# A change to a kernel

A Trainium2 kernel in raw Bass. Each change is traced through the code before it is run; then its result is given, and at the end why.

## The inputs

From the reference program:

~~~python
D_MODEL = 2048
BATCH = 1
SEQ = 512
DEPTH = 1
DEC_BATCH = 1
DEC_SEQ = 64
PAST_LEN = 256
CHUNK = 64
N_META = 16
EPS = 1e-6
MLSTM_H = 8
MLSTM_DH = 128
MLSTM_W = MLSTM_H * MLSTM_DH
HGRN_H = 4
HGRN_DK = 128
HGRN_DV = 128
HGRN_W = HGRN_H * HGRN_DV
RWKV_H = 8
RWKV_DH = 64
RWKV_W = RWKV_H * RWKV_DH
RWKV_RANK_W = 64
RWKV_RANK_A = 64
RWKV_GN_EPS = 64e-5
N_BRANCH = 3
A_SIZES = (MLSTM_W, MLSTM_W, MLSTM_W, MLSTM_H, MLSTM_H, MLSTM_W, MLSTM_W)
B_SIZES = (HGRN_H * HGRN_DK, HGRN_H * HGRN_DK, HGRN_W, HGRN_W)
C_SIZES = (RWKV_W, RWKV_W, RWKV_W, RWKV_RANK_W, RWKV_RANK_A, RWKV_W)
G_SIZES = (D_MODEL,) * N_BRANCH
A_COLS = sum(A_SIZES)
B_COLS = sum(B_SIZES)
C_COLS = sum(C_SIZES)
G_COLS = sum(G_SIZES)
N_IN = A_COLS + B_COLS + C_COLS + G_COLS
kernel_name = 'hybrid_mlstm_hgrn2_rwkv7_stream_step'
~~~

The reference program's inputs, by name, type and shape:

~~~text
x_prompt: float32 [1, 512, 2048]
x_sample: float32 [1, 64, 2048]
state_mlstm_C: float32 [1, 1, 8, 128, 128]
state_mlstm_n: float32 [1, 1, 8, 128]
state_mlstm_m: float32 [1, 1, 8]
state_hgrn_S: float32 [1, 1, 4, 128, 128]
state_rwkv_S: float32 [1, 1, 8, 64, 64]
cache_rwkv_shift: float32 [1, 1, 1, 2176]
meta_tokens: float32 [16, 2048]
norm_pre: float32 [1, 2048]
norm_post: float32 [1, 2048]
w_in: float32 [1, 2048, 15504]
mlstm_b_i: float32 [1, 8]
mlstm_b_f: float32 [1, 8]
mlstm_norm: float32 [1, 1024]
hgrn_lb_logits: float32 [1, 512]
hgrn_norm: float32 [1, 512]
rwkv_mu: float32 [1, 2176]
rwkv_w0: float32 [1, 512]
rwkv_w_up: float32 [1, 64, 512]
rwkv_a0: float32 [1, 512]
rwkv_a_up: float32 [1, 64, 512]
rwkv_k_k: float32 [1, 512]
rwkv_k_a: float32 [1, 512]
rwkv_r_k: float32 [1, 512]
rwkv_gn_g: float32 [1, 512]
rwkv_gn_b: float32 [1, 512]
w_proj_a: float32 [1, 1024, 2048]
w_proj_b: float32 [1, 512, 2048]
w_proj_c: float32 [1, 512, 2048]
w_out: float32 [1, 2048, 2048]
~~~

## The kernel

This version passes the check below. Parts that the changes do not touch are left out, as marked.

~~~python
from contextlib import ExitStack
import numpy as np
import concourse.bass as bass
from concourse import mybir
F32 = mybir.dt.float32
F32R = mybir.dt.float32r
ALU = mybir.AluOpType
ACT = mybir.ActivationFunctionType
AX = mybir.AxisListType
P = 128
D = 2048
KT = D // P
NS, NM, NP = 64, 16, 512
T = NS + NM + NP
# ... lines 15 to 21 left out
C0 = NS + NM
NCH = 5
START = [0] + [C0 + P * c for c in range(4)]
LEN = [C0] + [P] * 4
# ... lines 26 to 30 left out
LEVELS = 7
# ... lines 32 to 44 left out
def level_mask(lv):
    s, t = np.arange(P)[:, None], np.arange(P)[None]
    return ((t >> (lv + 1)) == (s >> (lv + 1))) & ((t >> lv) & 1 == 1) & ((s >> lv) & 1 == 0)
def firsts(lv):
    return np.array([j for j in range(P) if not (j >> lv) & 1])
def seconds(lv):
    return np.array([j for j in range(P) if (j >> lv) & 1])
def constants():
    s, t = np.arange(P)[:, None], np.arange(P)[None]
    apart = (s < NS) == (t < NS)
    live = apart & (s < C0) & (t < C0)
    full = {"ident": np.eye(P), "blocks": s // 64 == t // 64}
# ... lines 57 to 63 stand in the diff
    }
    at = {}
    for group in (full, masks):
        cols = 0
        for name, a in group.items():
            at[name] = (cols, cols + a.shape[1])
            cols += a.shape[1]
    return [np.concatenate(list(g.values()), 1).astype(np.float32) for g in (full, masks)], at
(FULL, MASKS), CONST_AT = constants()
# ... lines 73 to 80 left out
        self.base, self.per, self.i, self.j = base, per, i, j
# ... lines 82 to 100 left out
class Steps:
    def __init__(self, sem, names):
        self.sem, self.names, self.next = sem, names.split(), 0
        assert len(set(self.names)) == len(self.names)
    def after(self, i, step):
        return self.sem, i * len(self.names) + (self.names.index(step) + 1)
    def done(self, instruction, step):
        assert self.names[self.next % len(self.names)] == step, step
        self.next += 1
        return instruction.then_inc(self.sem, 1)
STEPS = {
# ... lines 112 to 120 left out
    "mlstm_vector": """
        scalars head_m n0 v_rows v_weighted decay_args probs state1 state2 state3 state4 states inside
        num den_size stats den den_inv aggr den_inv2 h_var gate1 gate2 gate3 gate h_scale h_unit n_out y""",
    "mlstm_scalar": """
        k_rows decays h_log h_rstd state_out""",
    "mlstm_tensor": """
        k_turned v_turned m_everywhere scores updates inside carried h_turned states_turned""",
    "mlstm_pool": """
        masked""",
    "rwkv_vector": """
        vectors negated streams_apart ranks1 a log_decay log_sums log_decay_sums k_step k kk_raw
        k_factor k_new r_step r bonus_terms end_decays rh kk_floor v_step v kk b kkh bh kh bE kE state0
        bonus z_step z bu0 bu1 uk0 uk1 yb0 yb1 yk0 yk1 low0 inv0 w1 z1 low1 inv1 low2 inv2 z2 low3 inv3
        gate low4 inv4 low5 inv5 low6 inv6 tv u0 state1 u1 state2 u2 state3 u3 state4 u4 state5
        y_centred y_unit y_affine y_bonus y""",
    "rwkv_scalar": """
        rank_exps decay_exps kk_squares kk_log kk_rsqrt kk_rows v_rows bE_rows kE_rows z_exp t0_0 t0_1
        t1_0 t1_1 t2_0 t2_1 t3_0 t3_1 t4_0 t4_1 t5_0 t5_1 t6_0 t6_1 tk out0 out1 out2 out3 out4
        y_squares y_log y_rstd state_out""",
    "rwkv_tensor": """
        ranks kk_lengths bonus_sums kk_turned v_turned bE_turned kE_turned bu_ uk_ yb_ yk_ uk_v turned0_0 turned0_1 au1 du1 au2 turned1_0 turned1_1 du2 au3 turned2_0 turned2_1
        du3 au4 turned3_0 turned3_1 du4 au5 turned4_0 turned4_1 du5 au6 turned5_0 turned5_1 du6
        turned6_0 turned6_1 solved u_carried0 y_part0 state_part0 u_carried1 state_part1 y_part1
        u_carried2 state_part2 y_part2 u_carried3 state_part3 y_part3 u_carried4 state_part4 y_part4
        y_sums states_turned y_square_sums""",
# ... lines 146 to 161 stand in the diff
    "norm_rows_scalar": """
        n_rows""",
    "shift_vector": """
        columns""",
# ... lines 166 to 188 left out
def build(nc, x_all, w_stream, full_in, masks_in, vecs_in, low_in, c0_in, hgrn_s0, rwkv_s0, norm_post,
          y_prompt, y_sample, c_p, n_p, m_p, hs_p, rs_p, sh_p, c_s, n_s, m_s, hs_s, rs_s, sh_s):
    ctx = ExitStack()
    with ctx:
        def sb(name, cols, dt=F32, rows=P):
            return ctx.enter_context(nc.sbuf_tensor(name, [rows, cols], dt))
        def sem(name):
            return ctx.enter_context(nc.semaphore(name))
        def steps(name):
            return Steps(sem(name), STEPS[name])
# ... lines 199 to 204 left out
        masks = sb("masks", MASKS.shape[1], mybir.dt.bfloat16)
# ... lines 206 to 217 left out
        eends, bend = sb("rwkv_end_decays", 8), sb("hgrn_end_decays", 8)
        bss = sb("o_sums", 10)[:, :].rearrange("p (a b) -> p a b", a=2)
# ... lines 220 to 225 left out
        bra, brb = br
# ... lines 227 to 246 left out
        def halves(bank, n=HALF):
# ... lines 248 to 252 left out
        def shift_in(act, f, n, dst, tile_done, evac_done):
# ... lines 254 to 257 left out
            return f(split2(dst[:, C0 + 2:T + 2]), prompt_part(src), ACT.Copy).then_inc(evac_done, 1)
        w_here = [sem(f"weights_loaded{k}") for k in range(2)]
        hi_done, lo_done = sem("weights_hi_done"), sem("weights_lo_done")
        tile_done, evac_done = sem("tile_product_done"), sem("tile_evacuated")
        consts_here, masks_here, vecs_here = sem("constants_loaded"), sem("masks_loaded"), sem("vectors_loaded")
        gates_out = [sem(f"gate_rows_stored{b}") for b in range(2)]
        y_out = sem("branch_rows_stored")
        x_here = [sem(f"x_rows_loaded{t}") for t in range(5)]
        x_sums, x_means, x_rstd = sem("x_sums_done"), sem("x_means_done"), sem("x_rstd_done")
        x_scaled = sem("x_rows_scaled")
        early_hi, early_lo = sem("first_blocks_hi_done"), sem("first_blocks_lo_done")
        x_turned, x_hi, x_lo = sem("x_turned"), sem("x_hi_done"), sem("x_lo_done")
        cv = Carver()
# ... lines 271 to 283 left out
        cv = Carver()
# ... lines 285 to 293 left out
        cv = Carver(6 * T)
# ... lines 295 to 311 left out
        cv = Carver()
# ... lines 313 to 322 left out
        kkT, bET, kET, vT = (cv(5 * 128, 5, 128) for _ in range(4))
        RST = cv(7 * 64, 7, 64)
        r_in = pk_all[:, 0:4, :].rearrange("p a b -> p (a b)")
        cv = Carver(x1)
# ... lines 327 to 338 left out
        cv = Carver(x2)
        DD1 = cv(1280, 10, 128)
        DDT = cv(1280, 10, 128)
        assert cv.at <= x3
        cv = Carver(x2)
        yc, ysq, yv = cv(T), cv(T), cv(T)
        pv = pk[:, 0:PAIR_VECS + 4]
# ... lines 346 to 352 stand in the diff
        BST = cv(7 * 128, 7, 128)
        on = PT[0]
        lbv = cv(8)
        bjunk = EE[:, 0:P]
        hgrn_end = cv.at
        cv = Carver(n_scr - KT * KEPT)
# ... lines 359 to 362 left out
        cv = Carver()
        gin = cv(6 * KEPT, 2, 3, KEPT)
        gs = cv(3 * KEPT, 3, KEPT)
        mz = [cv(KEPT) for _ in range(3)]
        assert cv.at <= n_scr - KT * KEPT
        cv = Carver()
# ... lines 369 to 374 left out
        ROW_TILES = [(t, p, m, a, b) for t, (p, m, (a, b)) in enumerate((p, m, ab) for p in range(2) for m, ab in enumerate(OUT_ROWS[p]))]
        def given_rows(a, b):
            cuts = [(lo, hi, x_all[lo + at:hi + at, :]) for lo, hi, at in ((a, min(b, NS), 0), (max(a, NS), b, NM)) if lo < hi]
            return [(lo - a, hi - a, src) for lo, hi, src in cuts]
        def wanted_rows(a, b):
            cuts = [(lo, hi, to) for lo, hi, to in ((a, min(b, NS), y_sample), (max(a, NS), b, y_prompt)) if lo < hi]
            return [(lo - a, hi - a, to[lo:hi, :] if to is y_sample else to[lo - NS:hi - NS, :]) for lo, hi, to in cuts]
        squares = pk_all[:, 4:8, :].rearrange("p a b -> p (a b)")[:, 0:5 * KT].rearrange("p (t n) -> p t n", t=5)
        state_in, rwkv_in, hgrn_in, states_out = sem("mlstm_state_loaded"), sem("rwkv_state_loaded"), sem("hgrn_state_loaded"), sem("states_stored")
# ... lines 384 to 390 stand in the diff
        USED_AT = [sum(m not in (7, 11, KT - 1) for m in range(k + 1)) for k in range(KT)]
        USED_PER_PAIR = USED_AT[KT - 1]
        out_sums = [sem(f"y_sums_done{p}") for p in range(2)]
        out_means = [sem(f"y_means_done{p}") for p in range(2)]
        out_rstd = [sem(f"y_rstd_done{p}") for p in range(2)]
        rows_done, stored = sem("y_rows_done"), sem("y_rows_stored")
        res_here = [sem(f"residual_loaded{k}") for k in range(5)]
        S0 = {k: steps(k) for k in ("setup_vector", "setup_scalar", "setup_tensor", "setup_pool")}
        A_ = {k: steps(k) for k in ("mlstm_vector", "mlstm_scalar", "mlstm_tensor", "mlstm_pool")}
        C_ = {k: steps(k) for k in ("rwkv_vector", "rwkv_scalar", "rwkv_tensor", "rwkv_pool")}
        B_ = {k: steps(k) for k in ("hgrn_vector", "hgrn_scalar", "hgrn_tensor")}
        A2 = {k: steps(k) for k in ("norm_rows_tensor", "norm_rows_scalar")}
        E_ = {k: steps(k) for k in ("shift_vector", "shift_tensor", "shift_scalar")}
        P_ = {k: steps(k) for k in ("merge_vector", "merge_scalar", "merge_tensor")}
        OUT_ = [{k: steps(f"{name}_{k}") for k in ("vector", "scalar", "tensor")} for name in ("out", "again")]
# ... lines 406 to 409 left out
        def _(sp):
# ... lines 411 to 418 left out
            sp.dma_start(masks[:, :], masks_in).then_inc(masks_here, 16)
# ... lines 420 to 436 left out
            with looped(sp, 0, NH_A) as i:
                for j in range(A_TILES):
# ... lines 439 to 442 left out
                    if j >= 5:
                        g = j - 5
                        row = sp.snap(i * A_GATES + g)
                        sp.wait_ge(evac_done, n + 1)
# ... lines 447 to 455 left out
            with looped(sp, 0, NP_C) as i:
                for j in range(C_TILES):
# ... lines 458 to 464 left out
                    if j >= 4:
                        g = j - 4
                        row = sp.snap(i * C_GATES + (NH_A * A_GATES + g))
                        sp.wait_ge(evac_done, n + 1)
# ... lines 469 to 480 left out
            with looped(sp, 0, NH_B) as i:
                for j in range(B_TILES):
                    n = Num(B_AT, B_TILES, i, j)
                    if j == 0:
                        sp.dma_start(BST[:, 0, :], hgrn_s0[bass.ds(i, 1)].rearrange("a v k -> (a v) k")).then_inc(hgrn_in, 16)
                    next_load(n)
                    if j >= 4:
                        g = j - 4
                        row = sp.snap(i * B_GATES + (NH_A * A_GATES + NP_C * C_GATES + g))
                        sp.wait_ge(evac_done, n + 1)
                        sp.dma_start(graw[bass.ds(row, 1)].rearrange("a p t -> (a p) t"), gbuf[g % 2][:, 0:KEPT]).then_inc(gates_out[g % 2], 16)
                sp.wait_ge(*B_["hgrn_vector"].after(i, "states"))
                sp.dma_start(hs_p[bass.ds(i, 1)].rearrange("a v k -> (a v) k"), BST[:, 5, :]).then_inc(states_out, 16)
                sp.dma_start(hs_s[bass.ds(i, 1)].rearrange("a v k -> (a v) k"), BST[:, 6, :]).then_inc(states_out, 16)
# ... lines 495 to 564 left out
        def _(pe):
            mm = nc.tensor.matmul
            turn = nc.tensor.transpose
            def product(n, stages=None, first=False, unevacuated=0, cols=FULL_COLS, in_pieces=False):
# ... lines 569 to 572 left out
                if not first:
                    pe.wait_ge(evac_done, n - (1 + unevacuated))
# ... lines 575 to 616 left out
            pt, vt, at = S0["setup_tensor"], S0["setup_vector"], S0["setup_scalar"]
# ... lines 618 to 621 left out
            pe.wait_ge(*vt.after(0, "ends"))
            pt.done(mm(brb[:, 0:56], ones8[:, :], ME[0:8, :, :].rearrange("p a b -> p (a b)"), start=True, stop=True), "ends_everywhere")
            pt, vt, at, gt = (A_[k] for k in ("mlstm_tensor", "mlstm_vector", "mlstm_scalar", "mlstm_pool"))
            with looped(pe, 0, NH_A) as i:
                def N(j):
                    return Num(A_AT, A_TILES, i, j)
                def turn_kv():
                    pe.wait_ge(evac_done, N(1) + 1)
# ... lines 630 to 637 left out
                def scores():
                    pe.wait_ge(*at.after(i, "k_rows"))
                    pe.wait_ge(*vt.after(i, "head_m"))
                    mm(bra[:, 0:SPLIT], ones8[:, :], DM[0:8, 0:SPLIT], start=True, stop=True)
                    pt.done(mm(bra[:, 512:512 + T - SPLIT], ones8[:, :], DM[0:8, SPLIT:T], start=True, stop=True), "m_everywhere")
                    pe.wait_ge(*vt.after(i, "v_rows"))
                    pe.wait_ge(evac_done, N(2) + 1)
                    for c in range(NCH):
                        tok = slice(START[c], START[c] + LEN[c])
                        last = mm(brb[0:LEN[c], P * c:P * c + LEN[c]], ak[:, tok], aq[:, tok], start=True, stop=True)
                    pt.done(last, "scores")
                def values():
                    pe.wait_ge(*vt.after(i, "decay_args"))
                    pe.wait_ge(*vt.after(i, "v_weighted"))
                    pe.wait_ge(*at.after(i, "k_rows"))
# ... lines 653 to 658 left out
                    pe.wait_ge(*vt.after(i, "probs"))
# ... lines 660 to 663 left out
                def carried():
                    pe.wait_ge(*vt.after(i, "states"))
# ... lines 666 to 669 left out
                def turn_h():
                    pe.wait_ge(*vt.after(i, "h_unit"))
# ... lines 672 to 691 left out
                pe.wait_ge(*vt.after(i, "y"))
                pe.wait_ge(*at.after(i, "state_out"))
            A2["norm_rows_tensor"].done(turn(bra[0:16, 0:P], nout[:, :, :].rearrange("p a b -> p (a b)"), ident), "n_turned")
            pt, vt, at, gt = (C_[k] for k in ("rwkv_tensor", "rwkv_vector", "rwkv_scalar", "rwkv_pool"))
            with looped(pe, 0, NP_C) as i:
                def N(j):
                    return Num(C_AT, C_TILES, i, j)
# ... lines 699 to 712 left out
                def bonus():
                    pe.wait_ge(*vt.after(i, "bonus_terms"))
# ... lines 715 to 722 left out
                def turn_to_rows(src, bank, step, ready):
                    pe.wait_ge(*vt.after(i, ready))
# ... lines 725 to 727 left out
                def pairs(lhs, rhs, step, free):
                    if step == "bu_":
                        pe.wait_ge(*vt.after(i, "kE"))
# ... lines 731 to 741 left out
                def level_a_d(lv):
                    pe.wait_ge(*vt.after(i, f"inv{lv - 1}"))
                    if lv == 1:
                        pe.wait_ge(*vt.after(i, "w1"))
                        pe.wait_ge(*at.after(i, "t0_1"))
                    pe.sem_inc(joins_begun, 1)
# ... lines 748 to 753 left out
                def level_d_a_d(lv):
                    pe.wait_ge(*vt.after(i, f"low{lv}"))
                    if lv > 1:
                        pe.wait_ge(*at.after(i, f"t{lv - 1}_1"))
                    pe.sem_inc(joins_begun, 1)
# ... lines 759 to 764 left out
                def turn_level(lv, h):
# ... lines 766 to 769 left out
                    pe.wait_ge(*vt.after(i, f"inv{lv}"))
# ... lines 771 to 774 left out
                def w1():
                    pe.wait_ge(*vt.after(i, "yk0"))
                    pe.wait_ge(*at.after(i, "v_rows"))
# ... lines 778 to 791 left out
                def from_state(c):
                    pe.wait_ge(*vt.after(i, "tv" if c == 0 else f"state{c}"))
# ... lines 794 to 799 left out
                def to_state(c):
# ... lines 801 to 822 left out
                    pe.wait_ge(*vt.after(i, f"u{c}"))
# ... lines 824 to 830 left out
                def means():
                    pe.wait_ge(*vt.after(i, "state5"))
# ... lines 833 to 841 left out
                def turn_states():
                    pe.wait_ge(*vt.after(i, "y_centred"))
# ... lines 844 to 860 left out
                for name, lhs, rhs in (("bu", bh, kkh), ("uk", kh, kkh), ("yb", bh, rh), ("yk", kh, rh)):
                    block += 3
                    plan.append((block, lambda name=name, lhs=lhs, rhs=rhs, free=free: pairs(lhs, rhs, f"{name}_", free)))
                    free = (vt.after(i, name + "1"),)
# ... lines 865 to 867 left out
                for lv in range(1, LEVELS):
# ... lines 869 to 875 left out
                for c in range(NCH):
# ... lines 877 to 881 left out
            pt, vt, at = (B_[k] for k in ("hgrn_tensor", "hgrn_vector", "hgrn_scalar"))
            with looped(pe, 0, NH_B) as i:
                def N(j):
                    return Num(B_AT, B_TILES, i, j)
                def turn_rows(src, bank, step):
# ... lines 887 to 908 stand in the diff
                    for c in range(1, NCH):
                        last = mm(bra[:, P * c + P:P * c + 2 * P], khtok[:, c, :], vbtok[:, c, :], start=True, stop=True)
                    last = mm(bra[:, P:2 * P], khtok[NS:C0, 0, :], vbtok[NS:C0, 0, :], start=True, stop=True)
                    pt.done(last, "updates")
                def outputs():
# ... lines 914 to 922 stand in the diff
                    for c in (1, 2, 3, 4, 0):
                        o = psum_col(c)
                        n = P if c else NS
                        last = turn(bra[:, o:o + n], on[0:n, c, :], ident[0:n, 0:n])
                    pt.done(last, "o_turned")
                def turn_k():
                    pe.wait_ge(*vt.after(i, "khat"))
                    turn_rows(khat, bra, "k_turned")
                def turn_v():
                    pe.wait_ge(evac_done, N(2) + 1)
                    pe.wait_ge(*at.after(i, "k_rows"))
                    turn_rows(bv, bra, "v_turned")
# ... lines 935 to 945 stand in the diff
            pt, vt, at = P_["merge_tensor"], P_["merge_vector"], P_["merge_scalar"]
            banks3 = [acc[0], acc[1], bra]
            RANGES = [range(0, 8), range(8, 12), range(12, 16)]
            with looped(pe, 0, KT // 2) as i:
                for j in range(2):
# ... lines 951 to 953 left out
                    for b in range(3):
                        if j:
                            pe.wait_ge(*vt.after(i, f"part{b}_0"))
                        elif b == 2:
                            pe.wait_ge(*vt.after(i, "part0_0"))
                        ks = RANGES[b]
                        for k in ks:
                            if j == 0:
                                pe.wait_ge(y_split, k + 1)
                            w = slice(P * k, P * k + P)
# ... lines 964 to 973 left out
                pe.wait_ge(*vt.after(i, "part1_1"))
            def turn_out(p, i, j):
                pe.wait_ge(evac_done, Num(OUT_AT + KT * p, 2, i, j) + (1 - KT))
# ... lines 977 to 997 left out
        def _(act):
# ... lines 999 to 1008 left out
            def plain(n, dst):
                f(split2(dst[:, 0:KEPT]), source(n), ACT.Copy).then_inc(evac_done, 1)
# ... lines 1011 to 1015 left out
            def in_order(n, dst, scale=1.0, meta=True):
                act.wait_ge(tile_done, n + 1)
                placed(dst, acc[SLOT_OF(n)], ACT.Copy, meta=meta, scale=scale).then_inc(evac_done, 1)
# ... lines 1019 to 1022 left out
            for t in range(5):
# ... lines 1024 to 1027 left out
                f(x_junk[0:r, :], xt[0:r, t, :], ACT.Square, accum_out=small[0:r, t:t + 1]).then_inc(x_sums, 1)
# ... lines 1029 to 1040 left out
            placed(XF[0:8, :], acc[0], ACT.Copy, rows=slice(32, 40)).then_inc(evac_done, 1)
# ... lines 1042 to 1064 left out
            with looped(act, 0, NH_A) as i:
                def N(j):
                    return Num(A_AT, A_TILES, i, j)
# ... lines 1068 to 1074 left out
                act.wait_ge(*G.after(i, "k_turned"))
# ... lines 1076 to 1078 left out
                f(split2(aeo[:, 0:KEPT]), source(N(3)), ACT.Exp, scale=-1.0).then_inc(evac_done, 1)
# ... lines 1080 to 1085 left out
                f(split2(aez[:, 0:KEPT]), src, ACT.Exp, scale=-1.0).then_inc(evac_done, 1)
# ... lines 1087 to 1108 left out
            with looped(act, 0, NP_C) as i:
                def N(j):
                    return Num(C_AT, C_TILES, i, j)
# ... lines 1112 to 1142 left out
                def rows_of(dst, bank, after, step):
                    act.wait_ge(*G.after(i, after))
                    S.done(f(dst[:, :, :].rearrange("p a b -> p (a b)"), bank[:, 0:5 * P], ACT.Copy), step)
# ... lines 1146 to 1153 left out
                def other_side(lv):
                    dst = DDT if lv else DD1
                    for h in range(2):
                        act.wait_ge(*G.after(i, f"turned{lv}_{h}"))
# ... lines 1158 to 1193 left out
            with looped(act, 0, NH_B) as i:
                def N(j):
                    return Num(B_AT, B_TILES, i, j)
                act.wait_ge(*V.after(i, "logit0"))
                S.done(f(lbv[:, 2:3], lbv[:, 1:2], ACT.Exp), "soft")
                act.wait_ge(tile_done, N(0) + 1)
                placed(bef, acc[SLOT_OF(N(0))], ACT.Exp, scale=-1.0)
                placed(bep, acc[SLOT_OF(N(0))], ACT.Exp).then_inc(evac_done, 1)
                split_hi(N(2))
                act.wait_ge(*V.after(i, "f"))
                S.done(f(AL, bef, ACT.Ln), "log_f")
                in_order(N(1), bq, meta=False)
                split_hi(N(3))
                act.wait_ge(*V.after(i, "log_sums"))
                S.done(f(qhat, AL, ACT.Exp), "decay_exp")
                act.wait_ge(*V.after(i, "end_args"))
                S.done(f(khat, khat, ACT.Exp), "end_exp")
                def level_exp(lv):
                    act.wait_ge(*V.after(i, f"args{lv}"))
                    S.done(f(EE, EE, ACT.Exp), f"exp{lv}")
                def rows_of(dst, after, step):
                    act.wait_ge(*G.after(i, after))
# ... lines 1216 to 1238 stand in the diff
                act.wait_ge(*S.after(i, "o_log"))
                S.done(f(bss[:, 1, :], bss[:, 1, :], ACT.Exp, scale=-0.5), "o_rstd")
                act.wait_ge(gates_out[0], i * 16 + 16 * (NH_A * 2 + NP_C * 2))
                plain(N(4), gbuf[0][:, :])
# ... lines 1243 to 1278 left out
            def evacuate(p, n, j):
                act.wait_ge(tile_done, n + 1)
                a, b = OUT_COLS[p]
                f(zt[j][:, 0:b - a], acc[SLOT_OF(n)][:, 0:b - a], ACT.Copy).then_inc(evac_done, 1)
# ... lines 1283 to 1306 left out
        def _(dve):
            v = nc.vector
            def split_lo(m):
                s = SLOT_OF(m)
                dve.wait_ge(hi_done, m + 1)
                v.tensor_tensor(wlo[:, s, :], wraw[:, s, :], whi[:, s, :].bitcast(F32), ALU.subtract).then_inc(lo_done, 1)
# ... lines 1313 to 1341 left out
            dve.wait_ge(evac_done, 1)
# ... lines 1343 to 1347 left out
            S.done(v.scalar_tensor_tensor(out=LF[0:8, :], in0=XF[0:8, :], scalar=0.0, in1=AB[0:8, :], op0=ALU.min, op1=ALU.subtract), "log_f")
            dve.wait_ge(*S.after(0, "log_f"))
# ... lines 1350 to 1366 left out
            dve.wait_ge(evac_done, 2)
# ... lines 1368 to 1375 left out
            dve.wait_ge(*S0["setup_scalar"].after(0, "ends"))
# ... lines 1377 to 1391 left out
            with looped(dve, 0, NH_A) as i:
                def N(j):
                    return Num(A_AT, A_TILES, i, j)
                def own(step):
                    dve.wait_ge(*V.after(i, step))
# ... lines 1397 to 1404 left out
                dve.wait_ge(*G.after(i, "v_turned"))
                v.tensor_copy(vtok[0:C0, 0, 0:P], brb[0:C0, 0:P])
                V.done(v.tensor_copy(vtok[:, 1:5, 0:P], brb[:, P:5 * P].rearrange("p (c n) -> p c n", c=4)), "v_rows")
# ... lines 1408 to 1419 left out
                dve.wait_ge(*Q.after(i, "masked"))
# ... lines 1421 to 1424 left out
                dve.wait_ge(*G.after(i, "updates"))
                dve.wait_ge(*S.after(i, "k_rows"))
                v.scalar_tensor_tensor(out=AST[:, 6, :], in0=AST[:, 0, :], scalar=pk[:, 20:21], in1=bra[:, 0:129], op0=ALU.mult, op1=ALU.add)
                V.done(v.tensor_copy(AST[:, 1, :], bra[:, 129:258]), "state1")
# ... lines 1429 to 1465 left out
                dve.wait_ge(evac_done, N(4) + 1)
# ... lines 1467 to 1473 left out
                V.done(v.scalar_tensor_tensor(out=agz[:, 0:KEPT], in0=az[:, 0:KEPT], scalar=pk[:, 25:26], in1=gz, op0=ALU.mult, op1=ALU.mult), "gate")
# ... lines 1475 to 1492 left out
            with looped(dve, 0, NP_C) as i:
                def N(j):
                    return Num(C_AT, C_TILES, i, j)
                def own(step):
                    dve.wait_ge(*V.after(i, step))
# ... lines 1498 to 1528 left out
                dve.wait_ge(evac_done, N(0) + 1)
# ... lines 1530 to 1537 left out
                dve.wait_ge(evac_done, N(1) + 1)
# ... lines 1539 to 1552 left out
                dve.wait_ge(evac_done, N(2) + 1)
# ... lines 1554 to 1573 left out
                dve.wait_ge(evac_done, N(3) + 1)
# ... lines 1575 to 1577 left out
                def masked(dst, h, name, bank, after, step):
# ... lines 1579 to 1621 left out
                V.done(v.tensor_scalar(ybuf[:, :], ybuf[:, :], 1.0, None, ALU.add), "z1")
# ... lines 1623 to 1653 left out
                        V.done(v.tensor_copy(RST[:, 1, :], bra[:, 256:320]), "state1")
# ... lines 1655 to 1679 left out
            with looped(dve, 0, NH_B) as i:
                def N(j):
                    return Num(B_AT, B_TILES, i, j)
                def own(step):
                    dve.wait_ge(*V.after(i, step))
# ... lines 1685 to 1688 left out
                def level_args(lv):
                    w = 1 << lv
                    if lv:
                        own(f"scaled{lv - 1}")
                    for a, b in regions(lv):
                        A = AL[:, a:b].rearrange("p (n two w) -> p n two w", two=2, w=w)
                        E = EE[:, a:b].rearrange("p (n two w) -> p n two w", two=2, w=w)
                        nb = (b - a) // (2 * w)
                        ref = A[:, :, 0, w - 1:w].to_broadcast([P, nb, w])
                        v.tensor_tensor(E[:, :, 1, :], A[:, :, 1, :], ref, ALU.subtract)
                        last = v.tensor_tensor(E[:, :, 0, :], ref, A[:, :, 0, :], ALU.subtract)
                    V.done(last, f"args{lv}")
                split_lo(N(1))
                v.memset(bq[:, NS:C0], 0.0)
                col = dve.snap(i + VEC["lb"])
                col2 = dve.snap(i + VEC["hgrn_norm"])
# ... lines 1705 to 1711 stand in the diff
                own("soft_inv")
                V.done(v.tensor_tensor(lbv[:, 6:7], lbv[:, 3:4], lbv[:, 2:3], ALU.mult), "softmax")
                own("softmax")
                V.done(v.tensor_tensor(lbv[:, 4:5], lbv[:, 6:7], lbv[:, 6:7], ALU.subtract), "bound")
                own("bound")
                V.done(v.tensor_scalar(lbv[:, 7:8], lbv[:, 4:5], -1.0, 1.0, ALU.mult, ALU.add), "rest")
                own("rest")
                dve.wait_ge(evac_done, N(0) + 1)
                v.tensor_scalar(bef, bef, 1.0, None, ALU.add)
                V.done(v.tensor_scalar(bep, bep, 1.0, None, ALU.add), "f1")
                own("f1")
                v.reciprocal(bef, bef)
                V.done(v.reciprocal(bep, bep), "f2")
                own("f2")
                V.done(v.tensor_scalar(bk, bep, lbv[:, 7:8], None, ALU.mult), "k")
                V.done(v.tensor_scalar(bef, bef, lbv[:, 7:8], lbv[:, 4:5], ALU.mult, ALU.add), "f3")
                own("f3")
                V.done(v.tensor_scalar(bef, bef, 1e-19, None, ALU.max), "f")
                split_lo(N(2))
                dve.wait_ge(*S.after(i, "log_f"))
                V.done(v.tensor_scalar(bef, AL, 1.0, None, ALU.mult), "log_copy")
                own("log_copy")
                V.done(v.tensor_tensor_scan(AL, mask("carry"), bef, 0.0, ALU.mult, ALU.add), "log_sums")
                own("log_sums")
                v.tensor_tensor(khat[:, 0:NS], AL[:, NS - 1:NS].to_broadcast([P, NS]), AL[:, 0:NS], ALU.subtract)
# ... lines 1737 to 1753 stand in the diff
                    if lv >= 2:
                        dve.wait_ge(*G.after(i, f"pairs{lv - 2}"))
                    for a, b in regions(lv):
                        def at(x, side):
                            return x[:, a:b].rearrange("p (n two w) -> p n two w", two=2, w=w)[:, :, side, :]
# ... lines 1759 to 1798 stand in the diff
                v.scalar_tensor_tensor(out=BST[:, 6, :], in0=BST[:, 0, :], scalar=bend[:, 0:1], in1=bra[:, 0:P], op0=ALU.mult, op1=ALU.add)
                V.done(v.tensor_copy(BST[:, 1, :], bra[:, P:2 * P]), "state1")
                for c in range(1, NCH):
                    own(f"state{c}")
                    V.done(v.scalar_tensor_tensor(out=BST[:, c + 1, :], in0=BST[:, c, :], scalar=bend[:, c + 1:c + 2],
                                                  in1=bra[:, P * c + P:P * c + 2 * P], op0=ALU.mult, op1=ALU.add), f"state{c + 1}" if c < 4 else "states")
                dve.wait_ge(evac_done, N(3) + 1)
                gz, ez = bz[:, 0:KEPT], bez[:, 0:KEPT]
                V.done(v.tensor_scalar(ez, ez, 1.0, None, ALU.add), "z1")
                own("z1")
                V.done(v.reciprocal(ez, ez), "z2")
                own("z2")
# ... lines 1811 to 1817 stand in the diff
                dve.wait_ge(*G.after(i, "o_turned"))
                own("gate")
                dve.wait_ge(y_out, i * 16 + 16 * (NH_A + NP_C))
                v.tensor_tensor(ybuf[:, 0:320], bra[:, 0:320], bz[:, 0:320], ALU.mult)
# ... lines 1822 to 1828 left out
            def merged(i, j, n, between=None):
# ... lines 1830 to 1832 left out
                for b in range(3):
                    if between:
                        between(b)
                    if b < 2:
                        dve.wait_ge(*G.after(i, f"proj{b}_{j}"))
# ... lines 1838 to 1915 left out
        def _(pool):
# ... lines 1917 to 1952 left out
                Q.done(g.tensor_tensor(WW[:, 1:5, :], WW[:, 1:5, :], m[:, P:2 * P].unsqueeze(1).to_broadcast([P, 4, P]), ALU.mult), "masked")
# ... lines 1954 to 1958 left out
            def row_scales(p, cols):
# ... lines 1960 to 1962 left out
                g.tensor_tensor(small[:, 40 + a:40 + b], small[:, 32 + a:32 + b], minus_half[:, :].to_broadcast([P, b - a]), ALU.pow).then_inc(out_rstd[p], 1)
# ... lines 1964 to 1974 left out
def _columns():
    aq, ak, av, ao, az = 0, 1024, 2048, 3088, 4112
    b, c, g = 5136, 7184, 9360
    at, gate = [None, c + 1536], 0
# ... lines 1979 to 2003 left out
    tiles = [_tile(gates, 0) if c is None else _tile(w_in, c) for c in _columns()]
# ... lines 2005 to 2042 left out
~~~

## The check

Each version is built for the chip and then run in the instruction-level simulator with its race detector on. The run must end, and the outputs must be finite and agree with the reference within bounds. A version can fail by a data race, a semaphore race, a deadlock, NaN or inf, wrong values, a read of memory that it has not written, or a refusal by the build. The simulator fills memory that was never written with NaN and refuses most reads of bytes that still belong to an earlier tile.

## Change 1, to the kernel above

~~~diff
--- before.py
+++ after.py
@@ -57,7 +57,7 @@
     masks = {
         "causal": np.concatenate([(s <= t) & live] + [s <= t] * 4, 1),
         "before": np.concatenate([(s < t) & live] + [s < t] * 4, 1),
-        "levels": np.concatenate([level_mask(lv)[:, seconds(lv)] for lv in range(LEVELS)] + [s == t], 1),
+        "levels": np.concatenate([np.tile(m[0:64, 0:64], (2, 1)) for m in [level_mask(lv) for lv in range(LEVELS - 1)] + [s == t]], 1),
         "down": np.concatenate([np.tile(level_mask(lv).T[0:64, firsts(lv)[0:32]], (2, 1)) for lv in range(LEVELS - 1)], 1),
         "up": level_mask(0)[:, seconds(0)],
         "carry": np.tile(~np.isin(np.arange(T), [0, NS] + START[1:]), (P, 1)),
@@ -146,16 +146,15 @@
     "rwkv_pool": """
         unit_blocks""",
     "hgrn_vector": """
-        logit logit0 soft_inv softmax bound rest f1 f2 k f3 f log_copy log_sums end_args args0 ends khat
-        meta_from_zero scaled0 args1 masked7 scaled1 args2 masked0
-        scaled2 args3 masked1 scaled3 args4 masked2 scaled4 args5 masked3 scaled5 args6 masked4 scaled6
-        masked5 masked6 state1
-        state2 state3 state4 states z1 z2 gate o_unit y""",
+        logit logit0 soft_inv softmax bound rest f1 f2 k f3 f log_copy log_sums end_args args0 scaled0 args1
+        ends khat meta_from_zero masked7 scaled1 args2 masked0 scaled2 args3 masked1 scaled3 args4 masked2
+        scaled4 args5 masked3 scaled5 args6 masked4 scaled6 masked5 masked6 state1 state2 state3 state4
+        states z1 z2 gate o_unit y""",
     "hgrn_scalar": """
-        soft log_f decay_exp end_exp exp0 k_rows exp1 exp2 exp3 v_rows exp4 exp5 exp6 o_sum0 o_sum1
+        soft log_f decay_exp end_exp exp0 exp1 k_rows exp2 exp3 exp4 exp5 v_rows exp6 o_sum0 o_sum1
         o_sum2 o_sum3 o_sum4 o_log o_rstd""",
     "hgrn_tensor": """
-        pairs7 k_turned pairs0 pairs1 pairs2 v_turned pairs3 pairs4 pairs5 pairs6 updates outputs
+        pairs7 pairs0 k_turned pairs1 pairs2 pairs3 v_turned pairs4 pairs5 pairs6 updates outputs
         o_turned""",
     "norm_rows_tensor": """
         n_turned""",
@@ -346,7 +345,7 @@
         cv = Carver()
         bq, bk, bv, bz, bez, bef, bep, AL, qhat, khat, EE = (cv(T) for _ in range(11))
         QK = [cv(T), cv(T)]
-        PS = cv(5 * 128, 5, 128)
+        PSD, PSX = (cv(5 * 64, 5, 64) for _ in range(2))
         PT = [cv(5 * 128, 5, 128) for _ in range(2)]
         khtok = cv(5 * 128, 5, 128)
         vbtok = cv(5 * 128, 5, 128)
@@ -384,7 +383,7 @@
         y_here = [sem(f"branch_rows_loaded{k}") for k in range(3)]
         g_here = [sem(f"gate_rows_loaded{k}") for k in range(2)]
         shift_out = sem("shift_rows_stored")
-        joins_begun, masks_begun = sem("joins_begun"), sem("masks_begun")
+        joins_begun, masks_begun, pairs_begun = sem("joins_begun"), sem("masks_begun"), sem("pairs_begun")
         y_hi, y_split, z_hi, z_split = sem("branch_hi_done"), sem("branch_split"), sem("merged_hi_done"), sem("merged_split")
         post_here = sem("norm_post_loaded")
         y_used = sem("branch_rows_used")
@@ -887,22 +886,28 @@
                     for c in range(NCH):
                         last = turn(bank[0:LEN[c], P * c:P * c + P], src[:, START[c]:START[c] + LEN[c]], ident)
                     pt.done(last, step)
+                sides = [slice(0, 64), slice(64, 128)]
+                def half_pairs(k, q, o):
+                    for c in range(NCH):
+                        for h, r in enumerate(sides):
+                            tok = slice(START[c] + 64 * h, START[c] + 64 * h + 64)
+                            last = mm(brb[r, o + 64 * c:o + 64 * c + 64], k[:, tok], q[:, tok], start=True, stop=True)
+                    return last
                 def level_pairs(lv):
-                    w = 1 << lv
-                    pe.wait_ge(*vt.after(i, f"scaled{lv}"))
-                    pe.wait_ge(*vt.after(i, f"masked{lv - 2 if lv >= 2 else LEVELS}"))
-                    for c in range(1 if lv == 6 else 0, NCH):
-                        q = QK[lv % 2][:, START[c]:START[c] + P]
-                        o = 512 * (lv % 2) + 64 * c
-                        last = mm(brb[:, o:o + 64], q, q.rearrange("p (n two w) -> p n two w", two=2, w=w)[:, :, 1, :], start=True, stop=True)
+                    pe.wait_ge(*vt.after(i, f"scaled{lv}" if lv else f"masked{LEVELS}"))
+                    pe.sem_inc(pairs_begun, 1)
+                    qk = QK[lv % 2]
+                    if lv < LEVELS - 1:
+                        last = half_pairs(qk, qk, 512 * (lv % 2))
+                    else:
+                        for c in range(1, NCH):
+                            last = mm(brb[0:64, 64 * c:64 * c + 64], qk[:, START[c]:START[c] + 64], qk[:, START[c] + 64:START[c] + P], start=True, stop=True)
                     pt.done(last, f"pairs{lv}")
                 def same_token():
                     pe.wait_ge(*vt.after(i, "k"))
                     pe.wait_ge(evac_done, N(1) + 1)
-                    for c in range(NCH):
-                        tok = slice(START[c], START[c] + LEN[c])
-                        last = mm(brb[0:LEN[c], P * c:P * c + LEN[c]], bk[:, tok], bq[:, tok], start=True, stop=True)
-                    pt.done(last, f"pairs{LEVELS}")
+                    pe.sem_inc(pairs_begun, 1)
+                    pt.done(half_pairs(bk, bq, 0), f"pairs{LEVELS}")
                 def updates():
                     pe.wait_ge(*at.after(i, "v_rows"))
                     mm(bra[:, 0:P], khtok[0:NS, 0, :], vbtok[0:NS, 0, :], start=True, stop=True)
@@ -914,9 +919,12 @@
                     pe.wait_ge(*vt.after(i, "states"))
                     pe.wait_ge(hgrn_in, 16 * i + 16)
                     for c in range(NCH):
-                        n = LEN[c]
-                        mm(brb[0:n, P * c:P * c + P], PS[0:n, c, 0:n], vbtok[0:n, c, :], start=True, stop=False)
-                        last = mm(brb[0:n, P * c:P * c + P], qhat[:, START[c]:START[c] + n], BST[:, c, :], start=False, stop=True)
+                        n, o = P if c else NS, slice(P * c, P * c + P)
+                        mm(brb[0:n, o], qhat[:, START[c]:START[c] + n], BST[:, c, :], start=True, stop=False)
+                        last = mm(brb[0:64, o], PSD[0:64, c, :], vbtok[0:64, c, :], start=False, stop=True)
+                        if c:
+                            mm(brb[64:128, o], PSD[64:128, c, :], vbtok[64:128, c, :], start=False, stop=False)
+                            last = mm(brb[64:128, o], PSX[0:64, c, :], vbtok[0:64, c, :], start=False, stop=True)
                     pt.done(last, "outputs")
                 def turn_o():
                     pe.wait_ge(*vt.after(i, "o_unit"))
@@ -935,11 +943,11 @@
                 for j in range(2):
                     product(N(j), cols=QUERY_COLS if j == 1 else FULL_COLS)
                 products([N(2), N(3), N(4), N(5)],
-                         [(8, same_token), (10, turn_k)]
-                         + [(at, lambda lv=lv: level_pairs(lv)) for lv, at in enumerate((12, 15, 20))]
-                         + [(22, turn_v)]
-                         + [(at, lambda lv=lv: level_pairs(lv)) for lv, at in ((3, 23), (4, 26), (5, 29), (6, 34))]
-                         + [(36, updates), (40, outputs), (50, turn_o)],
+                         [(7, same_token), (10, lambda: level_pairs(0)), (12, turn_k)]
+                         + [(at, lambda lv=lv: level_pairs(lv)) for lv, at in ((1, 14), (2, 17), (3, 20))]
+                         + [(23, turn_v)]
+                         + [(at, lambda lv=lv: level_pairs(lv)) for lv, at in ((4, 26), (5, 29), (6, 32))]
+                         + [(34, updates), (37, outputs), (47, turn_o)],
                          cols=[FULL_COLS, EVEN_COLS, EVEN_COLS, EVEN_COLS])
             pe.wait_ge(*E_["shift_vector"].after(0, "columns"))
             E_["shift_tensor"].done(turn(brb[0:64, 0:P], shpad[:, :], ident), "shift_turned")
@@ -1216,23 +1224,24 @@
                     f(dst[0:C0, 0, :], bra[0:C0, 0:P], ACT.Copy)
                     S.done(f(dst[:, 1:5, :].rearrange("p a b -> p (a b)"), bra[:, P:5 * P], ACT.Copy), step)
                 level_exp(0)
+                level_exp(1)
                 rows_of(khtok, "k_turned", "k_rows")
-                level_exp(1)
+                level_exp(2)
+                level_exp(3)
                 in_order(N(2), bv)
                 split_hi(N(4))
-                level_exp(2)
-                level_exp(3)
-                rows_of(vbtok, "v_turned", "v_rows")
                 level_exp(4)
                 level_exp(5)
+                rows_of(vbtok, "v_turned", "v_rows")
+                level_exp(6)
                 src = source(N(3))
                 f(split2(bz[:, 0:KEPT]), src, ACT.Copy)
                 f(split2(bez[:, 0:KEPT]), src, ACT.Exp, scale=-1.0).then_inc(evac_done, 1)
                 split_hi(N(5))
-                level_exp(6)
                 act.wait_ge(*G.after(i, "outputs"))
                 for c in range(NCH):
-                    last = f(bjunk[0:LEN[c], :], brb[0:LEN[c], P * c:P * c + P], ACT.Square, accum_out=bss[0:LEN[c], 0, c:c + 1])
+                    n = P if c else NS
+                    last = f(bjunk[0:n, :], brb[0:n, P * c:P * c + P], ACT.Square, accum_out=bss[0:n, 0, c:c + 1])
                     S.done(last, f"o_sum{c}")
                     act.wait_ge(*S.after(i, f"o_sum{c}"))
                 S.done(f(bss[:, 1, :], bss[:, 0, :], ACT.Ln, scale=1.0 / P, bias=eps[:, 0:1]), "o_log")
@@ -1705,7 +1714,6 @@
                 v.tensor_copy(lbv[:, 5:6], vecs[:, bass.ds(col2, 1)])
                 V.done(v.tensor_copy(lbv[:, 0:1], vecs[:, bass.ds(col, 1)]), "logit")
                 own("logit")
-                v.memset(PS[:, :, :], 0.0)
                 V.done(v.tensor_tensor(lbv[:, 1:2], lbv[:, 0:1], lbv[:, 0:1], ALU.subtract), "logit0")
                 dve.wait_ge(*S.after(i, "soft"))
                 V.done(v.reciprocal(lbv[:, 3:4], lbv[:, 2:3]), "soft_inv")
@@ -1737,17 +1745,6 @@
                 v.tensor_tensor(khat[:, NS:C0], AL[:, C0 - 1:C0].to_broadcast([P, NM]), AL[:, NS:C0], ALU.subtract)
                 V.done(v.tensor_tensor(khat[:, C0:T].rearrange("p (c n) -> p c n", c=4), AL[:, C0 + P - 1:T:P].unsqueeze(2).to_broadcast([P, 4, P]),
                                        AL[:, C0:T].rearrange("p (c n) -> p c n", c=4), ALU.subtract), "end_args")
-                level_args(0)
-                split_lo(N(3))
-                dve.wait_ge(*S.after(i, "end_exp"))
-                dve.wait_ge(evac_done, N(1) + 1)
-                v.tensor_copy(bend[:, 0:2], qhat[:, NS - 1:C0:NM])
-                V.done(v.tensor_copy(bend[:, 2:6], qhat[:, C0 + P - 1:T:P]), "ends")
-                v.tensor_tensor(khat, khat, bk, ALU.mult)
-                own("ends")
-                V.done(v.tensor_tensor(qhat, qhat, bq, ALU.mult), "khat")
-                own("khat")
-                V.done(v.memset(qhat[:, NS:C0], 0.0), "meta_from_zero")
                 def level_scaled(lv):
                     w = 1 << lv
                     dve.wait_ge(*S.after(i, f"exp{lv}"))
@@ -1759,40 +1756,51 @@
                         v.tensor_tensor(at(QK[lv % 2], 1), at(EE, 1), at(bq, 1), ALU.mult)
                         last = v.tensor_tensor(at(QK[lv % 2], 0), at(EE, 0), at(bk, 0), ALU.mult)
                     V.done(last, f"scaled{lv}")
-                def chosen(bits, shape):
-                    return bits.bitcast(mybir.dt.uint16).unsqueeze(1).to_broadcast(shape)
+                def chosen(lv):
+                    mo = CONST_AT["levels"][0] + 64 * lv
+                    return masks[:, mo:mo + 64].unsqueeze(1)
                 def level_masked(lv):
-                    w, first = 1 << lv, 1 if lv == 6 else 0
-                    n = NCH - first
                     dve.wait_ge(*G.after(i, f"pairs{lv}"))
                     own(f"masked{lv - 1 if lv else LEVELS}")
                     dve.sem_inc(masks_begun, 1)
-                    mo = CONST_AT["levels"][0] + 64 * lv
-                    o = 512 * (lv % 2) + 64 * first
-                    V.done(v.copy_predicated(PS[:, first:NCH, :].rearrange("p c (n two w) -> p c n two w", two=2, w=w)[:, :, :, 1, :],
-                                             chosen(masks[:, mo:mo + 64].rearrange("p (n w) -> p n w", w=w), [P, n, 64 // w, w]),
-                                             brb[:, o:o + 64 * n].rearrange("p (c n w) -> p c n w", c=n, w=w)), f"masked{lv}")
+                    o = 512 * (lv % 2)
+                    bank = brb[:, o:o + 5 * 64].rearrange("p (c n) -> p c n", c=5)
+                    V.done(v.copy_predicated(PSD[:, :, :], chosen(lv).bitcast(mybir.dt.uint16).to_broadcast([P, NCH, 64]), bank), f"masked{lv}")
+                def level_last():
+                    dve.wait_ge(*G.after(i, f"pairs{LEVELS - 1}"))
+                    V.done(v.tensor_copy(PSX[0:64, 1:5, :], brb[0:64, 64:320].rearrange("p (c n) -> p c n", c=4)), f"masked{LEVELS - 1}")
                 def same_token():
                     dve.wait_ge(*G.after(i, f"pairs{LEVELS}"))
-                    dve.sem_inc(masks_begun, 1)
-                    mo = CONST_AT["levels"][0] + 64 * LEVELS
-                    mk = masks[:, mo:mo + P]
-                    v.copy_predicated(PS[0:C0, 0, 0:C0], mk[0:C0, 0:C0].bitcast(mybir.dt.uint16), brb[0:C0, 0:C0])
-                    V.done(v.copy_predicated(PS[:, 1:5, :], chosen(mk, [P, 4, P]), brb[:, P:5 * P].rearrange("p (c n) -> p c n", c=4)), f"masked{LEVELS}")
+                    V.done(v.tensor_tensor(PSD[:, :, :], brb[:, 0:320].rearrange("p (c n) -> p c n", c=5),
+                                           chosen(LEVELS - 1).to_broadcast([P, NCH, 64]), ALU.mult), f"masked{LEVELS}")
+                level_args(0)
+                split_lo(N(3))
+                dve.wait_ge(evac_done, N(1) + 1)
                 level_scaled(0)
                 level_args(1)
+                dve.wait_ge(*S.after(i, "end_exp"))
+                v.tensor_copy(bend[:, 0:2], qhat[:, NS - 1:C0:NM])
+                V.done(v.tensor_copy(bend[:, 2:6], qhat[:, C0 + P - 1:T:P]), "ends")
+                v.tensor_tensor(khat, khat, bk, ALU.mult)
+                own("ends")
+                V.done(v.tensor_tensor(qhat, qhat, bq, ALU.mult), "khat")
+                own("khat")
+                V.done(v.memset(qhat[:, NS:C0], 0.0), "meta_from_zero")
                 same_token()
                 level_scaled(1)
                 level_args(2)
-                split_lo(N(4))
                 for lv in range(LEVELS):
-                    level_masked(lv)
-                    if lv == 4:
-                        split_lo(N(5))
+                    if lv < LEVELS - 1:
+                        level_masked(lv)
+                    else:
+                        level_last()
+                    if lv == 2:
+                        split_lo(N(4))
                     if lv + 2 < LEVELS:
                         level_scaled(lv + 2)
                     if lv + 3 < LEVELS:
                         level_args(lv + 3)
+                split_lo(N(5))
                 dve.wait_ge(states_out, i * 32 + 16 * (2 * NH_A + 2 + 4 * NP_C))
                 dve.wait_ge(*G.after(i, "updates"))
                 dve.wait_ge(hgrn_in, i * 16 + 16)
@@ -1811,7 +1819,7 @@
                 V.done(v.scalar_tensor_tensor(out=gz, in0=gz, scalar=lbv[:, 5:6], in1=ez, op0=ALU.mult, op1=ALU.mult), "gate")
                 dve.wait_ge(*S.after(i, "o_rstd"))
                 for c in range(NCH):
-                    n = LEN[c]
+                    n = P if c else NS
                     last = v.tensor_scalar(on[0:n, c, :], brb[0:n, P * c:P * c + P], bss[0:n, 1, c:c + 1], None, ALU.mult)
                 V.done(last, "o_unit")
                 split_lo(N(6))
~~~

### Trace

1. The diff, hunk by hunk.
 - `levels` mask: six 64x64 level masks plus an identity, each tiled to 128 rows. Width goes from 7*64+128=576 to 7*64=448.
 - Step lists of `hgrn_vector`, `hgrn_scalar` and `hgrn_tensor` are reordered.
 - `PS` (640 columns) becomes `PSD` and `PSX` (320 each).
 - New semaphore `pairs_begun`.
 - PE: `half_pairs` writes brb in two 64-partition halves; `level_pairs` waits and level 6 change; `same_token` is halved.
 - PE `outputs`: state product first, then `PSD` and `PSX`. Chunk 0 covers 64 rows.
 - PE plan numbers move.
 - ACT: exp order, and row counts of the squares.
 - DVE: `memset(PS)` is removed, the ends/khat block moves, masking is rewritten, `split_lo(N(4))` and `split_lo(N(5))` move, `o_unit` covers fewer rows.

2. Do the step lists match the issue order, given the assertion in `done`?
 - DVE: end_args, args0, scaled0, args1, ends, khat, meta_from_zero, masked7, scaled1, args2. The loop gives lv0: masked0 scaled2 args3; lv1: masked1 scaled3 args4; lv2: masked2 scaled4 args5; lv3: masked3 scaled5 args6; lv4: masked4 scaled6; then masked5, masked6. The list is identical.
 - ACT: exp0 exp1 k_rows exp2 exp3 exp4 exp5 v_rows exp6. Identical.
 - PE plan 7, 10, 12, 14, 17, 20, 23, 26, 29, 32, 34, 37, 47: pairs7 pairs0 k_turned pairs1 pairs2 pairs3 v_turned pairs4 pairs5 pairs6 updates outputs o_turned. Identical.

3. Mask values. `chosen(lv)` reads columns 64*lv for lv 0..5, and `chosen(LEVELS - 1)` reads block 6, the identity. `level_mask(lv)` depends only on index bits up to lv+1, at most 6 bits for lv=5, so the 0:64 corner repeated on partitions 64..127 is the mask of the second half. Other masks are addressed through `CONST_AT`, which is recomputed. The operand is [P,1,64], bitcast between two 2-byte types, then broadcast to [P,5,64]: the same kinds of view as before.

4. Products. `half_pairs` at c=0, h=0 takes tokens 0..63 and h=1 takes 64..127; at c=4, h=1 it ends at 464+64=... START[4]=80+384=464... corrected: START[4] is 80+128*3=464, so h=1 ends at 592, which is T=64+16+512. No overrun. Outputs are 64x64 at partitions 0 and 64, columns o+64c, so 0..319 or 512..831, each inside one bank. K is 128. A start partition of 64 is a legal column tile.

5. Is anything unwritten read by the c=0 second half? Tokens 64..127 of `QK` were already read at levels 0 to 5 by the old full 128-column operand. For the same token, `bq[:, NS:C0]` is memset and the rest is evacuated, behind `evac_done, N(1) + 1`. `bk` is complete at step k. Rows 64..127 of `PSD` chunk 0 hold unwanted but written values; `outputs` reads only `PSD[0:64, 0]`.

6. The removed `memset(PS)`: who initialises `PSD`? The same-token `tensor_tensor` writes all 128x5x64, reading brb 0:320 on all partitions, which both halves wrote. Levels 0 to 5 then overwrite masked entries only. `PSX[0:64, 1:5]` is written whole by `level_last`; chunk 0 of `PSX` is never read. The multiply has one PSUM input and an SBUF output, which is legal.

7. Level 6: lhsT is tokens START..+63 and rhs is START+64..+127, so brb[0:64, 64c..] is [first-half s, second-half t]. Every pair qualifies, so no mask is needed. Levels 0 to 5 in two halves plus this block cover every s<t.

8. WAR on brb: `level_pairs` lost its `masked{lv-2}` wait. pairs2 writes bank 0 and waits scaled2, and scaled2 is signalled after masked0 on one counted semaphore. pairs3 waits scaled3, after masked1; pairs6 waits scaled6, after masked4. pairs0 waits masked7, which also lies past scaled0. pairs1 writes bank 1 after scaled1, past the previous head's o_unit. Each count needs every earlier increment, so the orders hold, and DVE reads one bank while PE writes the other.

9. WAR on `QK`: scaled2 onwards waits pairs{lv-2}. The next head's scaled0 and scaled1 come after DVE has waited pairs6 and pairs5. `PSD` and `PSX` of the previous head are read by `outputs`; DVE waits o_rstd and `o_turned` before the next head.

10. Moved DVE block. `level_scaled(0)` now precedes ends. It needs bq (the moved `evac_done, N(1) + 1` wait stands just before it), bk (own f3 is past k) and exp0. qhat and khat are still read after the `end_exp` wait, and `own("ends")` and `own("khat")` are kept. `level_args(1)` waits own scaled0 before refilling EE.

11. Can the three engines lock? PE 7 needs only k and evacuation of N(1). DVE reaches masked7 from ACT's end_exp and exp0 and PE's pairs7. PE 10 needs masked7, PE 12 khat, PE 14 scaled1, which needs exp1, placed before ACT waits k_turned. ACT exp2 needs args2; exp3 needs args3, past masked0 (pairs0 at 10). ACT then evacuates N(2). `split_hi(N(4))` follows, and DVE's `split_lo(N(4))` after masked2 waits for it.
 The stage count per product is left out. If it is 16, N(2) ends at 16, before pairs2 at 17, and turn_v at 23 finds N(2) evacuated. pairs4 at 26 needs scaled4, behind exp4, behind `split_hi(N(4))`: satisfied. ACT waits v_turned only after exp5, which needs args5 (scaled4). exp6 needs args6, behind scaled5 and masked3; no later PE step enters. pairs6 is at 32, where N(3) ends.

12. `split_lo(N(5))` now comes before `updates` is awaited. It needs `split_hi(N(5))`, behind evacuation of N(3), which PE finishes about stage 32 without needing states. PE reaches `updates` at 34 on v_rows; `outputs` at 37 then waits for states, which DVE can reach. The weight loads' waits are left out; the printed gate waits begin only at j=4. No cycle appears.

13. `outputs` accumulation. At c=1, the K=128 product sets rows 0..127, columns 128..255 with start; `PSD[0:64]` adds to rows 0..63; `PSD[64:128]` with `vbtok[64:128]` adds to rows 64..127; `PSX[0:64]` with `vbtok[0:64]` adds there too. The Trainium skill's PSUM page says first_mm clears bits over bank x quadrants. The next start in that bank comes after chunk c has all its additions, so no partial sum is lost. c=4 lies in the second bank at 512..639. Operand partition bases agree in each pair.

14. Is this a bank conflict between row tiles? `PSD[64:128]` and `PSX[0:64]` are 64-row tiles at rows 64 and 0, writing the same bank and quadrants back to back. The Trainium skill states that two TensorE writes from different row tiles there can collide, unless synchronised. No semaphore stands between them. On silicon this is a real exposure; whether the simulator's detector treats same-queue matmuls as conflicting is not shown. It stays an open risk.

15. Fewer rows at chunk 0: `bss` rows 64..79 of column 0 are no longer written, yet `o_log` reads all 128 partitions. Rows 80..127 were never written by the squares either, so an initialisation must exist; its line is left out. An engine operand starting at 80 is unlikely, so it probably reaches row 64. `on` and `turn_o` use 64 rows, and meta outputs are not wanted.

16. Weighing: masks, coverage, initialisation, bank reuse and waits close. The riskiest new access is the pair of row-tiled accumulations into brb[64:128]. Its sums are kept in program order by the single PE queue, with `start=False` after the state product, but physical overlap is not closed. The forecast is a pass, with a bank conflict as the main alternative.

Verdict before the run: it passes the check (chance of passing: 77 in 100).

### Result

The version failed with a data race.

~~~text
PsumBankConflict: PSUM bank conflict (core 0): PE WRITE(branch1) and the earlier PE WRITE(branch1) both use PSUM bank 6, partitions 64-95, and nothing orders them: the earlier instruction is PE instruction #12228 and engine PE is only synchronized with PE instructions through #12205. PSUM collision: two Tensor Engine matmuls from different row tiles (stationary operands at SBUF partitions 64 and 0, tiling mode 64x64) write the same PSUM bank quadrant (partitions 64-127 and 64-127) without ordering. The PE array runs different row tiles of one tiling mode concurrently; on trn2 this is NRT error 1004 (PSUM_COLLISION) at 4 or more fp32 columns per matmul and silently wrong sums at 1-2 columns.
Prior Instruction I-3981 :  PE Matmult out=[dt.float32@branch1_set+65664:[[1024, 64], [1, 128]]] in=[dt.float32@scratch_set+1109136:[[17168, 64], [1, 128]], dt.float32@scratch_set+1106512:[[17168, 64], [1, 64]]] start_tensor_calc=False stop_tensor_calc=False tile_size=(64, 64) tile_position=(64, 64) 
Current Instruction I-3982 :  PE Matmult out=[dt.float32@branch1_set+65664:[[1024, 64], [1, 128]]] in=[dt.float32@scratch_set+10384:[[17168, 64], [1, 128]], dt.float32@scratch_set+8080:[[17168, 64], [1, 64]]] start_tensor_calc=False stop_tensor_calc=True tile_size=(64, 64) tile_position=(0, 64) 
~~~

## Trying a fix

Step 14 found this fault: I-3981 is the `PSD[64:128, c, :]` product, I-3982 the `PSX[0:64, c, :]` one, at chunk 1, with stationary operands at partitions 64 and 0, both into bank 6. Stacking both stationaries in `PSX` leaves one 128-row product.

~~~diff
--- before.py
+++ after.py
@@ -924,6 +924,5 @@
                         last = mm(brb[0:64, o], PSD[0:64, c, :], vbtok[0:64, c, :], start=False, stop=True)
                         if c:
-                            mm(brb[64:128, o], PSD[64:128, c, :], vbtok[64:128, c, :], start=False, stop=False)
-                            last = mm(brb[64:128, o], PSX[0:64, c, :], vbtok[0:64, c, :], start=False, stop=True)
+                            last = mm(brb[64:128, o], PSX[:, c, :], vbtok[:, c, :], start=False, stop=True)
                     pt.done(last, "outputs")
                 def turn_o():
@@ -1768,4 +1767,6 @@
                     V.done(v.copy_predicated(PSD[:, :, :], chosen(lv).bitcast(mybir.dt.uint16).to_broadcast([P, NCH, 64]), bank), f"masked{lv}")
                 def level_last():
+                    own(f"masked{LEVELS - 2}")
+                    v.tensor_copy(PSX[64:128, 1:5, :], PSD[64:128, 1:5, :])
                     dve.wait_ge(*G.after(i, f"pairs{LEVELS - 1}"))
                     V.done(v.tensor_copy(PSX[0:64, 1:5, :], brb[0:64, 64:320].rearrange("p (c n) -> p c n", c=4)), f"masked{LEVELS - 1}")
~~~

Every stationary operand in `outputs` now starts at partition 0, so no two row tiles meet in a bank. The copy waits for `masked5`, and `outputs` waits for `states`, past `masked6`. Step counts and space stay the same. The 128-row, 64-column product at partition 64 already occurs in `half_pairs`. The remaining risk is a fault hidden so far: `bss` rows 64 to 79, later heads, or the final values. Chance of passing: 83 in 100.

The patched version passed the check.

The pass confirms that one 128-row product from `PSX` removes the conflict and that the outputs agree within bounds. The two edits ran only together, and the patched version was not run on a chip. It is a cure: no pair of row tiles is left there to order. It gives up the two separate second-half products and adds an SBUF copy per head. The printed code shows no other such place to mend.

## Why change 1 failed

The rule that decides the case stands in the Trainium skill's PSUM page: different row tiles may not write one PSUM bank and quadrant at the same time, and software has to keep them apart. Before the change, one product per chunk, `PS[0:n, c, 0:n]` with `vbtok[0:n, c, :]`, started at partition 0 in `outputs`, so no second row tile existed there. A chip would be harmed: that page and the message give error 1004 at four or more fp32 columns, and these products have 128.

The trace in hindsight. Step 14 cited the rule for the right pair, yet left it as "an open risk" because the detector's treatment of same-queue matmuls "is not shown". The rule needs no detector: it asks software for synchronisation, and the two printed `mm` calls have none between them.

Step 16 then leaned on sums "kept in program order by the single PE queue". Queue order does not keep different row tiles of one tiling mode apart. Step 13 was right that the accumulation bits are safe, but that does not separate the two writes in time.

Step 15's doubt about `bss` rows 64 to 79 was no fault: the patched version keeps those row counts and passes. Step 3 gave a false reason for a true result: `level_mask(lv)` compares all index bits above `lv`, and the 0:64 corner serves both halves because inside either half bit 6 is the same for `s` and `t`. The stage count of 16 in steps 11 and 12 is an assumption, because its line is left out. The wait orders of steps 8 to 12 hold as far as printed, and the patched version keeps them.

To carry over. When a change splits a contraction into pieces at different SBUF start partitions, list the row tile, bank and output quadrant of each matmul. Two different row tiles of one tiling mode on one bank and quadrant, with nothing that makes the later one wait until the earlier one has completed, are a fault even on the same queue.
